# A change to a kernel

A Trainium2 kernel in raw Bass. Each change is traced through the code before it is run; then its result is given, and at the end why.

## The inputs

From the reference program:

~~~python
D_MODEL = 1024
BATCH = 1
SEQ = 512
DEPTH = 2
N_MIXERS = 2
N_DN_LAYERS = (DEPTH + 1) // 2
N_MLA_LAYERS = DEPTH // 2
DN_NK = 8
DN_NV = 16
DN_DK = 128
DN_DV = 128
DN_K_DIM = DN_NK * DN_DK
DN_V_DIM = DN_NV * DN_DV
DN_CONV_CH = 2 * DN_K_DIM + DN_V_DIM
DN_IN = DN_CONV_CH + DN_V_DIM + 4 * DN_NV
DN_CONV_W = 5
DN_CONV_PAD = DN_CONV_W // 2
DN_CHUNK = 64
MLA_H = 8
MLA_NOPE = 128
MLA_ROPE = 64
MLA_V = 128
MLA_QR = 384
MLA_KVR = 256
MLA_IN = MLA_QR + MLA_KVR + MLA_ROPE
MLA_ROPE_THETA = 10000.0
MLA_QBLOCK = 128
N_EXPERTS = 16
N_GROUPS = 4
EXPERTS_PER_GROUP = N_EXPERTS // N_GROUPS
TOP_K = 2
D_FF_EXPERT = 256
DEEPNORM_ALPHA = (2 * DEPTH) ** 0.25
DEEPNORM_BETA = (8 * DEPTH) ** -0.25
LN_EPS = 1e-5
RMS_EPS = 1e-6
kernel_name = "hybrid_deltanet_mla_grouped_moe_deepnorm"
~~~

The reference program's inputs, by name, type and shape:

~~~text
x: float32 [1, 512, 1024]
positions: int32 [1, 512]
dn_w_in: float32 [1, 1024, 6208]
dn_conv_w: float32 [1, 5, 4096]
dn_a_log: float32 [1, 2, 16]
dn_dt_bias: float32 [1, 2, 16]
dn_norm_w: float32 [1, 128]
dn_w_out: float32 [1, 2048, 1024]
mla_w_in: float32 [1, 1024, 704]
mla_q_norm: float32 [1, 384]
mla_w_qb: float32 [1, 384, 1536]
mla_kv_norm: float32 [1, 256]
mla_w_kvb: float32 [1, 256, 2048]
mla_w_out: float32 [1, 1024, 1024]
ln1_g: float32 [2, 1024]
ln1_b: float32 [2, 1024]
ln2_g: float32 [2, 1024]
ln2_b: float32 [2, 1024]
router_w: float32 [1024, 16]
router_bias: float32 [16]
moe_w_gate: float32 [2, 16, 1024, 256]
moe_w_up: float32 [2, 16, 1024, 256]
moe_w_down: float32 [2, 16, 256, 1024]
~~~

## The kernel

This version passes the check below. Parts that the changes do not touch are left out, as marked.

~~~python
from contextlib import ExitStack
import numpy as np
import concourse.bass as bass
from concourse import mybir
ALU = mybir.AluOpType
ACT = mybir.ActivationFunctionType
AX = mybir.AxisListType
F32 = mybir.dt.float32
P = 128
D = 1024
SEQ = 512
TT = SEQ // P
# ... lines 13 to 20 left out
LEVELS, BASE = 7, 4
BLK = 1 << BASE
NL = LEVELS - BASE
NEG_EG, EG, BETA, COEF, EGL, GRAW = range(6)
C_ID, C_ONE, C_TF, C_TB, C_SF, C_SB = (P * n for n in range(6))
C_LEV = 6 * P
C_JLT = C_LEV + NL * P
# ... lines 28 to 38 left out
def constants():
# ... lines 40 to 47 left out
    for l in range(BASE, LEVELS):
        b = 1 << l
        at = C_LEV + (l - BASE) * P
# ... lines 51 to 68 left out
        self.at, self.per, self.before, last = {}, {}, {}, {}
        for name, bank in names:
# ... lines 71 to 74 left out
def phase(nc, ctx, prefix="", left=None, behind=()):
# ... lines 76 to 79 left out
            nc.all_engine_barrier()
        else:
            left.extend(made)
    def sem(name):
        made.append(nc.alloc_semaphore(name=prefix + name))
        return made[-1]
    ctx.callback(end)
    return sem
PROJECT = [("proj0", 0), ("proj1", 1), ("proj2", 0), ("proj3", 1)]
PREPARE = [("tr0", 4), ("tr1", 5), ("tr2", 6), ("tr3", 7)]
TURN_O = [("oT0", 6), ("oT1", 7)]
OUTPUT = [(f"y{n}", n % 2) for n in range(8)]
GATES = [("z0", 0), ("z1", 1)]
OUTPUT_EARLY, OUTPUT_LATE = [(f"y{n}", 0) for n in range(4)], [(f"y{n}", n % 2) for n in range(4, 8)]
PREPARE_LATE = [("kT", 2), ("qT", 3), ("KK", 2), ("KQ", 3)]
def dn_uses(following, projecting, earlier):
    last = not following
    names = OUTPUT[:4] if last else OUTPUT_EARLY * earlier
    if last:
        names += OUTPUT[4:]
# ... lines 100 to 106 stand in the diff
    for s in range(4):
        for d in range(2):
            if s:
                names.append((f"kq{s}{d}", 4 + d))
            names += [(f"w{s}{d}", 2 + d), (f"os{s}{d}", 6 + d)]
    names += TURN_O
    if projecting:
        names += PROJECT
    if last:
        names += [(f"end{n}", n % 2) for n in range(8)]
    return Uses(names)
def backwards(row):
    (step, count), = row.ap[1:]
    return bass.AP(row.tensor, row.offset + step * (count - 1), [list(row.ap[0]), [-step, count]])
def head_zero(n):
    return isinstance(n, int) and n == 0
def rsqrt(nc, t, pool, out, x, eps, added, count):
    row = lambda at: t["const"][:, at:at + out.shape[-1]]
    nc.gpsimd.tensor_tensor(out, x, row(eps), ALU.add).then_inc(added, 1)
    pool.wait_ge(added, count)
    return nc.gpsimd.tensor_tensor(out, out, row(C_HALF), ALU.pow)
def delta_net(nc, t, dram):
# ... lines 129 to 132 left out
    ident, ones = c[:, C_ID:C_ID + P], c[:, C_ONE:C_ONE + P]
    tri = [c[:, C_TF:C_TF + P], c[:, C_TB:C_TB + P]]
    after = [c[:, C_SF:C_SF + P], c[:, C_SB:C_SB + P]]
    before = [after[1], after[0]]
    with ExitStack() as ctx:
        def sb(name, shape):
            return ctx.enter_context(nc.sbuf_tensor(name, shape, F32))
        sem = phase(nc, ctx)
# ... lines 141 to 147 left out
        A, X = (t["wd"][:, 1, f].rearrange("p (c t n) -> p c t n", c=2, t=TT) for f in range(2))
        kq_sq = X.rearrange("p c t n -> p c (t n)")
# ... lines 150 to 153 left out
        sq = sb("sq", [P, 2, SEQ])
        kq = sb("kq", [P, 2, TT, P])
        kqT = sb("kqT", [P, 2, TT, P])
        v, zs, W = (t["late"][:, at * D:(at + 1) * D].rearrange("p (a b n) -> p a b n", a=a, n=P) for at, a in enumerate((2, TT, 2)))
# ... lines 158 to 161 left out
        TU = [[forms[:, dd, 1 - dd if which else dd] for dd in range(2)] for which in range(2)]
# ... lines 163 to 165 left out
        raw_blk, S = sb("raw_blk", [P, BLK, BLK]), sb("S", [P, BLK, BLK])
# ... lines 167 to 177 left out
        bvec = sb("bvec", [P, 2, 2 * NV])
        wba = sb("wba", [P, KD, 4 * NV])
        ba = oT[:, 0, 0:2].rearrange("p a (b g) -> p (a b) g", g=4 * NV)
        cols = tapr[0:4 * KD, 0]
        tmp = A[:, 0].rearrange("p t n -> p (t n)").rearrange("p (f t g) -> p f t g", f=4, t=TT)
        full = [sem(f"dn_full{b}") for b in range(8)]
        ident_in, small_in, ba_in = sem("ident_in"), sem("small_in"), sem("ba_in")
        w_in = [sem(f"w_in{n}") for n in range(4)]
        z_in, taps_in = sem("z_in"), sem("taps_in")
        o_in = [sem(f"o_in{n}") for n in range(2)]
        link, alink = sem("dve_link"), sem("act_link")
        xT_ready = sem("xT_ready")
        gates_ready, raw_ready, beta_ready = sem("gates_ready"), sem("raw_ready"), sem("beta_ready")
        sums_ready = sem("sums_ready")
        gb_ready, span_ready, dec_ready, at_ready, qkd_ready = (sem(n) for n in ("gb_ready", "span_ready", "dec_ready", "at_ready", "qkd_ready"))
        turned_gates, gates_kept, first_spans_in, spans_in, later_in, decay_ready = (sem(n) for n in ("turned_gates", "gates_kept", "first_spans_in", "spans_in", "later_in", "decay_ready"))
        T_ready, U_ready = sem("T_ready"), sem("U_ready")
        rows_in, beta_kept, beta_in, forms_zero = (sem(n) for n in ("rows_in", "beta_kept", "beta_in", "forms_zero"))
        A_kept, blocks_in, solve_step, T_solved, T_kept = (sem(n) for n in ("A_kept", "blocks_in", "solve_step", "T_solved", "T_kept"))
        T_in, moved = sem("T_in"), sem("moved")
# ... lines 198 to 204 stand in the diff
        osq_ready, oss_ready, og_ready, oT_ready, y_ready = (sem(n) for n in ("osq_ready", "oss_ready", "og_ready", "oT_ready", "y_ready"))
        tap_ready, first_tap_ready, res_scaled = sem("tap_ready"), sem("first_tap_ready"), sem("res_scaled")
        zeroed, zero_filled = sem("zeroed"), sem("zero_filled")
        rs_ready, kq_rs_ready = sem("rs_ready"), sem("kq_rs_ready")
        rs_added, kq_rs_added = sem("rs_added"), sem("kq_rs_added")
        cols_in, cols_turned, weighted, weights_summed = (sem(n) for n in ("cols_in", "cols_turned", "weighted", "weights_summed"))
        weights = wba[:].rearrange("p k (j e) -> p k j e", e=NE)
        rows = Arrival(nc, t, sb, sem, 0, summed=lambda n: (y_ready, 1 + 8 * (NK - 1) + n + 1), part_banks=(2, 3))
        zeros = t["gains"][0:CAP, 1, 1]
        kq_next, kqT_next = (t["gains"][:, 0, at].rearrange("p (c t n) -> p c t n", c=2, t=TT) for at in range(2))
        v_next = t["gains"][:, 1, 0].rearrange("p (c t n) -> p c t n", c=2, t=TT)
        def keys_of(n):
            return (kq, kqT, v) if head_zero(n) else (kq_next, kqT_next, v_next)
        earlier = {0: 2, 1: 2, 2: 2, 3: 1, 4: 4, 5: 4, 6: 1, 7: 1}
        base = {b: n + FIRST_HEAD.per.get(b, 0) for b, n in earlier.items()}
        def read_of(name, i):
            h = i + 1
            if name[:-1] in ("tr", "proj", "z", "y", "oT", "end"):
                n = int(name[-1])
                if name[:-1] == "tr":
                    return (v_ready, h * 2 + n - 1) if n >= 2 else (kq_ready, h * 2 + 2 - n)
                return {"proj": (conv_ready, (h + 1) * 4 + n + 1), "z": (zs_ready, i * 2 + n + 1),
                        "y": (y_ready, 1 + (i - 1) * 8 + n + 1), "end": (y_ready, 1 + i * 8 + n + 1), "oT": (oT_ready, 1 + i * 2 + n + 1)}[name[:-1]]
            if name in ("kT", "qT"):
                return kqT_ready, h * 2 + (1 if name == "kT" else 2)
            if name in ("KK", "KQ"):
                return (at_ready if name == "KK" else mask_ready), h * 2 + 2
            a, b = int(name[-2]), int(name[-1])
            if name[0] in "XYV":
                per = 2 * NL - 2 * (name[0] == "Y")
                return {"X": xm_ready, "Y": T_ready, "V": U_ready}[name[0]], i * per + (a - BASE) * 2 + b + 1
            if name[:2] == "kq":
                return oq_ready, i * 6 + (a - 1) * 2 + b + 1
            if name[0] == "w":
                return vn_ready, i * 8 + a * 2 + b + 1
            return o_step, 1 + i * 8 + a * 2 + b + 1
        def last_read(uses, b, i):
            if b < 2:
                return (y_ready, 1 + (NK - 2) * 8) if uses is LAST else (conv_ready, (i + 1) * 4 + 3 + b)
            if head_zero(i):
                return {2: (at_ready, 2), 3: (mask_ready, 2), 4: (kq_ready, 2), 5: (kq_ready, 1), 6: (v_ready, 1), 7: (v_ready, 2)}[b]
            if b < 4:
                return vn_ready, (i - 1) * 8 + 6 + b - 1
            return (oq_ready, (i - 1) * 6 + 4 + b - 3) if b < 6 else (oT_ready, 1 + (i - 1) * 2 + b - 5)
        def nth(uses, name, i):
            b, k = uses.at[name]
            if uses is FIRST_HEAD:
                return b, earlier[b] + k
            if uses is FIRST:
                return b, base[b] + k
            done = base[b] + FIRST.per.get(b, 0)
            if uses is MAIN:
# ... lines 257 to 259 left out
        def merged(which, h, l, tt=None):
            b = 1 << l
            one, other = (TU[which][dd][:, h, 0] for dd in range(2))
# ... lines 263 to 277 left out
        def _(sp):
            x_dram = dram["x"][0].rearrange("(t p) n -> p t n", p=P)
            sp.dma_start(ident, dram["const"][:, C_ID:C_ID + P]).then_inc(ident_in, 16)
# ... lines 281 to 287 left out
            def load_w(n, late):
                at = (lambda off, w: slice(off, off + w)) if isinstance(n, int) else (lambda off, w: bass.ds(off, w))
                for ct in range(4):
                    off = [n * P, K_OFF + n * P, V_OFF + n * 2 * P, V_OFF + n * 2 * P + P][ct]
                    if late:
                        sp.wait_ge(conv_ready, (n - 1) * 4 + ct + 1)
                    sp.dma_start(wqkv[:, ct], w_dram[:, :, at(off, P)]).then_inc(w_in[ct], 16)
            def load_z(n, late):
                at = (lambda off, w: slice(off, off + w)) if isinstance(n, int) else (lambda off, w: bass.ds(off, w))
                if late:
                    sp.wait_ge(zs_ready, n * 2)
                sp.dma_start(wz[:], w_dram[:, :, at(Z_OFF + n * 2 * P, 2 * P)]).then_inc(z_in, 16)
            def load_spans(n):
                at = slice(2 * n, 2 * n + 2) if isinstance(n, int) else bass.ds(2 * n, 2)
                sp.wait_ge(dec_ready, n * 2)
                for d in range(2):
                    by_head = spans.rearrange("p (h d) n -> p h d n", d=2)
                    sp.dma_start(by_head[:, :, d], t["gate_rows"][d * NV:(d + 1) * NV][at].partition_broadcast(P)).then_inc(spans_in, 16)
# ... lines 306 to 313 left out
                    sp.dma_start(raw_blk[d * 64:d * 64 + 64].rearrange("p r c -> p (r c)"), t["A_rows"]).then_inc(blocks_in, 16)
            def place_solved(n):
                sp.wait_ge(T_solved, n + 1)
                sp.dma_start(t["T_rows"].rearrange("f q n -> q f n"), T_blk[:].rearrange("p f r c -> p f (r c)")).then_inc(T_kept, 16)
                sp.wait_ge(T_kept, (n + 1) * 16)
                sp.wait_ge(forms_zero, n + 1)
                for b in range(P // BLK // 2):
                    place_blocks(sp, b)
            def solve_blocks(n):
                take_blocks(n)
                place_solved(n)
            load_w(0, False)
            tap_rows = cw_dram.rearrange("j (c n) -> (j c) n", n=P)
            sp.dma_start(tapr[:, 0], tap_rows[0:P]).then_inc(taps_in, 16)
            sp.dma_start(tapr[0:4 * NK, 1], tap_rows[P:5 * 4 * NK]).then_inc(taps_in, 16)
            for d in range(2):
                mask = dram["const"][:, (C_SB, C_SF)[d]:(C_SB, C_SF)[d] + P].rearrange("p (a n) -> p a n", a=1).to_broadcast([P, TT, P])
                sp.dma_start(later[:, d].rearrange("p (t n) -> p t n", t=TT), mask).then_inc(later_in, 16)
            sp.dma_start(c[:, C_ROW:], dram["const"][:, C_ROW:]).then_inc(rows_in, 16)
            load_z(0, False)
# ... lines 334 to 349 stand in the diff
                solve_blocks(n + 1)
                load_z(n + 1, True)
            for j, (name, layer) in enumerate((("ln1_g", 0), ("ln1_b", 0), ("ln1_g", 1), ("ln1_b", 1))):
                sp.dma_start(cols[j * KD:(j + 1) * KD], dram[name][layer].rearrange("(k p) -> k p", p=P)).then_inc(cols_in, 16)
                sp.dma_start(t["gain_cols"][:, layer, j % 2].rearrange("p (c a) -> p c a", a=2), dram[name][layer].rearrange("(c p a) -> p c a", p=P, a=2)).then_inc(t["gain_cols_in"], 16)
            sp.wait_ge(conv_ready, NK * 4)
            load_gate_up(sp, t, dram, 0, 0)
            take_blocks(NK - 1)
            sp.wait_ge(v_ready, NK * 2)
            sp.wait_ge(kq_ready, NK * 2)
            sp.wait_ge(dec_ready, NK * 2)
            load_gate_up(sp, t, dram, 0, 1)
            place_solved(NK - 1)
            load_z(NK - 1, True)
            sp.wait_ge(moved, (NK - 1) * 3)
            load_rows_of_norm(sp, t, dram, 0)
            sp.wait_ge(zero_filled, 32)
            load_rows_of_norm(sp, t, dram, 1)
            sp.wait_ge(qkd_ready, NK * 4)
            load_gate_up(sp, t, dram, 0, 2)
            sp.wait_ge(U_ready, NK * 2 * NL)
# ... lines 371 to 377 left out
        def _(pe):
# ... lines 379 to 390 left out
            for n in range(8):
# ... lines 392 to 397 left out
                for k in range(4):
                    mm = pe.transpose(ps[b][:, k * P:(k + 1) * P], res[:, tt, (half * 4 + k) * P:(half * 4 + k + 1) * P], ident)
# ... lines 400 to 415 left out
            def log_sums():
# ... lines 417 to 422 left out
                for tt in range(TT):
                    mm = pe.transpose(ps[6][0:2 * NV, tt * P:(tt + 1) * P], gt[:, GRAW, tt], ident)
                mm.then_inc(full[6], 1)
                for tt in range(TT):
                    mm = pe.transpose(ps[7][0:2 * NV, tt * P:(tt + 1) * P], gt[:, BETA, tt], ident)
                mm.then_inc(full[7], 1)
            def turn_taps():
                pe.wait_ge(taps_in, 32)
                pe.wait_ge(ba_ready, 1)
                pe.transpose(ps[2][:, 0:P], tapr[:, 0], ident)
                pe.transpose(ps[2][:, P:5 * 4 * NK], tapr[0:4 * NK, 1], ident[0:4 * NK, 0:4 * NK]).then_inc(full[2], 1)
# ... lines 434 to 456 left out
            def prepare(uses, i, n):
                pe.wait_ge(silu_ready, n * 4 + 2)
                for ct in (1, 0, 2, 3):
# ... lines 460 to 462 left out
                    for tt in range(TT):
                        mm = pe.transpose(bank[:, tt * P:(tt + 1) * P], conv[:, ct, tt * P:(tt + 1) * P], ident)
                    done(mm, uses, f"tr{ct}")
            def turn_kq(uses, i, n):
                for ct, name in ((1, "kT"), (0, "qT")):
                    pe.wait_ge(kq_ready, n * 2 + (1 if ct else 2))
                    bank = begin(uses, name, i)
                    for tt in range(TT):
                        mm = pe.transpose(bank[:, tt * P:(tt + 1) * P], keys_of(n)[0][:, ct, tt], ident)
# ... lines 472 to 479 left out
            def body(i, uses):
# ... lines 481 to 492 left out
                if earlier:
                    for n in range(4 if following else 8):
                        fill.append((uses, "y", i, i - 1, n))
                def filler(n=1):
                    for _ in range(n):
                        if fill:
                            one = fill.pop(0)
                            for h in range(2):
                                project_out(*one, h)
                if not following:
                    pe.wait_ge(cols_in, 64)
                    pe.wait_ge(*last_read(uses, 2, i))
                    pe.matmul(ps[2][:, 0:4 * KD], cols[:], ident[0:4 * KD, 0:4 * KD], start=True, stop=True).then_inc(cols_turned, 1)
                    filler(4)
                    pe.wait_ge(weighted, 1)
                def make_x(l, h):
                    if l == BASE:
                        pe.wait_ge(T_in, (i + 1) * 16 * P // BLK)
                    else:
                        pe.wait_ge(T_ready, i * (2 * NL - 2) + (l - BASE - 1) * 2 + h + 1)
                    bank = begin(uses, f"X{l}{h}", i)
                    for tt in range(TT):
# ... lines 515 to 523 stand in the diff
                    for tt in range(TT):
                        mm = pe.matmul(bank[:, tt * P:(tt + 1) * P], X[:, h, tt], W[:, h, tt], start=True, stop=True)
                    done(mm, uses, f"V{l}{h}")
# ... lines 527 to 541 stand in the diff
                    for n in range(4, 8):
                        if n == 6:
                            turn_kq(uses, i, i + 1)
                        if earlier:
                            for h in range(2):
                                project_out(uses, "y", i, i - 1, n, h)
                    scores(uses, i, i + 1)
                pe.wait_ge(z_in, (i + 1) * 16)
                for step in range(4):
                    for d in range(2):
                        tt = 3 - step if d else step
                        if step:
                            pe.wait_ge(S_ready, i * 6 + (step - 1) * 2 + d + 1)
                            bank = begin(uses, f"kq{step}{d}", i)
                            S2 = St[:, d].rearrange("p h n -> p (h n)")
                            pe.matmul(bank[:, 0:256], kqT[:, 1, tt], S2, start=True, stop=True)
                            mm = pe.matmul(bank[:, 256:512], kqT[:, 0, tt], S2, start=True, stop=True)
                            done(mm, uses, f"kq{step}{d}")
                    make_z(step, (0, KD - 2 if step < 3 else KD))
                    for d in range(2):
# ... lines 562 to 564 left out
                        else:
                            pe.wait_ge(U_ready, i * 2 * NL + 2 * NL)
# ... lines 567 to 587 left out
                def turn_o():
                    banks = [begin(uses, f"oT{h}", i) for h in range(2)]
                    for n, tiles in enumerate(((1, 2), (0, 3))):
                        pe.wait_ge(og_ready, i * 2 + n + 1)
                        for h in range(2):
                            for tt in tiles:
                                mm = pe.transpose(banks[h][:, tt * P:(tt + 1) * P], zs[:, tt, h], ident)
# ... lines 595 to 637 left out
        def _(act):
            def got(uses, name, i):
                b, n = nth(uses, name, i)
                act.wait_ge(full[b], n + 1)
                return ps[b]
            act.sem_inc(oT_ready, 1)
            for n in range(8):
# ... lines 645 to 647 left out
                act.copy(xT[:, half * 4:half * 4 + 4, tt * P:(tt + 1) * P], ps[b][:].rearrange("p (k n) -> p k n", k=4)).then_inc(xT_ready, 1)
            act.wait_ge(full[2], 1)
            act.copy(ba.rearrange("p t g -> p (t g)"), ps[2][:, 0:256]).then_inc(ba_ready, 1)
# ... lines 651 to 662 left out
            def middle_tap(uses, i, n, ct):
                bank = got(uses, f"proj{ct}", i)
# ... lines 665 to 678 left out
            def take_gates(n):
# ... lines 680 to 682 left out
                act.copy(gb[:], fields[:, :, :, 2 * n:2 * n + 2] if isinstance(n, int) else fields[:, :, :, bass.ds(2 * n, 2)]).then_inc(gb_ready, 1)
            def prepare(uses, i, n):
                for ct in (1, 0):
                    bank = got(uses, f"tr{ct}", i)
                    if not head_zero(n):
                        act.wait_ge(ss_ready, n * 2)
                        act.wait_ge(U_ready, n * 2 * NL)
                    act.activation(kq_sq[:, ct], bank[:], ACT.Square).then_inc(sq_ready, 1)
                for h in range(2):
                    bank = got(uses, f"tr{2 + h}", i)
                    act.mul(keys_of(n)[2][:, h].rearrange("p t n -> p (t n)"), bank[:], 0.5).then_inc(v_ready, 1)
            def prepare_late(uses, i, n):
                for ct, name in ((1, "kT"), (0, "qT")):
                    bank = got(uses, name, i)
                    act.copy(keys_of(n)[1][:, ct].rearrange("p t n -> p (t n)"), bank[:]).then_inc(kqT_ready, 1)
# ... lines 698 to 702 left out
            def move_keys(n):
                act.wait_ge(v_ready, n * 2 + 2)
                act.wait_ge(kqT_ready, n * 2 + 2)
                act.wait_ge(kq_ready, n * 2 + 2)
                for to, of in ((kqT, kqT_next), (v, v_next), (kq, kq_next)):
                    act.copy(to.rearrange("p c t n -> p (c t n)"), of.rearrange("p c t n -> p (c t n)")).then_inc(moved, 1)
            def window(uses, i, n):
                middle_tap(uses, i, n, 0)
                for ct in range(1, 4):
                    middle_tap(uses, i, n, ct)
                    act_silu(n, ct - 1)
                    if ct == 2:
                        place_half(n - 1)
            def body(i, uses):
                following, projecting = uses is not LAST, uses in (FIRST, MAIN)
                def z_tanh(n):
                    bank = got(uses, f"z{n}", i)
                    act.wait_ge(oss_ready, 1 + i * 2)
                    act.activation(sq[:, n], bank[:], ACT.Tanh, scale=0.5).then_inc(zt_ready, 1)
                for l in range(BASE, LEVELS):
                    for h in range(2):
                        if l > BASE:
                            act.wait_ge(U_ready, i * 2 * NL + 2 * (l - BASE) - 2 + h + 1)
# ... lines 726 to 731 stand in the diff
                    decays(i + 1)
                    prepare(uses, i, i + 1)
                    prepare_late(uses, i, i + 1)
                def square_o(n):
                    act.wait_ge(o_step, 1 + i * 8 + 6 + 2 * n)
                    act.wait_ge(zs_ready, i * 2 + n + 1)
                    act.activation(sq[:, n].rearrange("p (t m) -> p t m", t=2), z_pair(o, n), ACT.Square).then_inc(osq_ready, 1)
                for step in range(4):
                    if step == 3:
                        square_o(0)
                    for d in range(2):
                        tt = 3 - step if d else step
                        bank = got(uses, f"w{step}{d}", i)
                        if step < 3:
                            for h in range(2):
                                ins = act.mul(vs[:, d, h], bank[:, h * P:(h + 1) * P], gb[:, COEF * TT + tt, d, h:h + 1])
                            ins.then_inc(vs_ready, 1)
                        act.copy(vn[:, d].rearrange("p h n -> p (h n)"), bank[:, 0:2 * P]).then_inc(vn_ready, 1)
                    if step == 1:
                        z_tanh(0)
# ... lines 752 to 758 left out
                def take_o():
                    for h in range(2):
                        bank = got(uses, f"oT{h}", i)
# ... lines 762 to 801 left out
        def _(pool):
# ... lines 803 to 875 left out
            nc.gpsimd.dma_start(t["gate_rows"], W[0:2 * NV, 0].rearrange("p t n -> p (t n)")).then_inc(gates_kept, 16)
# ... lines 877 to 881 left out
            nc.gpsimd.dma_start(t["beta_rows"], W[0:2 * NV, 1].rearrange("p t n -> p (t n)")).then_inc(beta_kept, 16)
# ... lines 883 to 903 left out
        def _(dve):
# ... lines 905 to 909 left out
            def got(uses, name, i):
                b, n = nth(uses, name, i)
                dve.wait_ge(full[b], n + 1)
                return ps[b]
# ... lines 914 to 940 left out
            nc.vector.tensor_copy(W[0:2 * NV, 0].rearrange("p t n -> p (t n)"), ps[6][0:2 * NV]).then_inc(turned_gates, 1)
            dve.wait_ge(full[7], 1)
            nc.vector.tensor_copy(W[0:2 * NV, 1].rearrange("p t n -> p (t n)"), ps[7][0:2 * NV]).then_inc(turned_gates, 1)
# ... lines 944 to 954 left out
            def convolve(uses, i, n, ct, first=False, taps_of=(2, 0, 1, 3, 4)):
# ... lines 956 to 961 left out
                else:
                    bank = got(uses, f"proj{ct}", i)
# ... lines 964 to 991 left out
            def key_sums(n):
                for done, ct in enumerate((1, 0)):
                    dve.wait_ge(sq_ready, n * 2 + done + 1)
                    nc.vector.tensor_reduce(kq_ss[:, ct * TT:(ct + 1) * TT], kq_sq[:, ct].rearrange("p (t n) -> p t n", t=TT), AX.X, ALU.add).then_inc(ss_ready, 1)
# ... lines 996 to 1004 left out
            def mask_scores(uses, i, n):
                by_tile = lambda bank: bank[:].rearrange("p (t n) -> p t n", t=TT)
                bank = got(uses, "KK", i)
# ... lines 1008 to 1010 left out
                bank = got(uses, "KQ", i)
# ... lines 1012 to 1025 left out
            def body(i, uses):
# ... lines 1027 to 1033 left out
                if earlier:
                    for n, slot in enumerate((3, 5, 7, 9)):
                        jobs.setdefault(slot, []).append(lambda n=n: add_output("y", n if following else 4 + n))
# ... lines 1037 to 1041 left out
                def add_output(name, n):
                    bank = got(uses, f"{name}{n}", i)
                    tt, half = (n // 2, n % 2) if name == "end" else (n % TT, n // TT)
                    y = res[:, tt, half * 512:(half + 1) * 512]
                    nc.vector.tensor_tensor(y, y, bank[:], ALU.add).then_inc(y_ready, 1)
                def weight_rows():
                    dve.wait_ge(t["router_in"], 32)
                    dve.wait_ge(cols_turned, 1)
                    w = t["router_w"].rearrange("p k (j e) -> p k j e", j=1).to_broadcast([P, KD, 4, NE])
                    by = ps[2][:, 0:4 * KD].rearrange("p (j k e) -> p k j e", k=KD, e=1).to_broadcast([P, KD, 4, NE])
                    nc.vector.tensor_tensor(weights, w, by, ALU.mult).then_inc(weighted, 1)
                def centre_weights():
                    dve.wait_ge(weights_summed, 1)
                    dve.wait_ge(weighted, 1)
                    for layer in range(2):
                        total = ps[3][:, 32 * layer:32 * layer + NE].rearrange("p (k e) -> p k e", k=1).to_broadcast([P, KD, NE])
                        nc.vector.scalar_tensor_tensor(out=t["route_w"][:, layer], in0=total, scalar=-1.0 / D, in1=weights[:, :, 2 * layer], op0=ALU.mult, op1=ALU.add).then_inc(t["route_ready"], 1)
                    nc.vector.tensor_copy(t["route_c"][:], ps[3][:, 0:4 * NE].rearrange("p (l j e) -> p l j e", l=2, j=2)[:, :, 1]).then_inc(t["route_ready"], 1)
                def mask_x(l, h):
                    bank = got(uses, f"X{l}{h}", i)
                    at = C_LEV + (l - BASE) * P
                    m = c[:, at:at + P].rearrange("p (o a) -> p o a", o=1).to_broadcast([P, TT, P])
                    nc.vector.tensor_tensor(X[:, h], bank[:].rearrange("p (t n) -> p t n", t=TT), m, ALU.mult).then_inc(xm_ready, 1)
                def update(which, l, h):
                    bank = got(uses, f"{'YV'[which]}{l}{h}", i)
                    change = bank[:].rearrange("p (a e b) -> p a e b", e=2, b=1 << l)
                    nc.vector.tensor_tensor(merged(which, h, l), merged(which, h, l), change, ALU.subtract).then_inc(U_ready if which else T_ready, 1)
                def z_silu(n):
                    dve.wait_ge(zt_ready, i * 2 + n + 1)
                    b = uses.at[f"z{n}"][0]
                    by_tile = lambda a: a.rearrange("p (t m) -> p t m", t=2)
                    nc.vector.scalar_tensor_tensor(out=z_pair(zs, n), in0=by_tile(sq[:, n]), scalar=1.0, in1=by_tile(ps[b][:]), op0=ALU.add, op1=ALU.mult).then_inc(zs_ready, 1)
                between("window")
                for l in range(BASE, LEVELS):
                    slot = 4 * (l - BASE)
                    for h in range(2):
# ... lines 1078 to 1087 stand in the diff
                    if earlier:
                        for n in range(4, 8):
                            add_output("y", n)
                    mask_scores(uses, i, i + 1)
                def gate_o(n):
                    dve.wait_ge(zs_ready, i * 2 + n + 1)
                    dve.wait_ge(o_step, 1 + i * 8 + 6 + 2 * n)
                    nc.vector.tensor_tensor(z_pair(zs, n), z_pair(zs, n), z_pair(o, n), ALU.mult)
                    dve.wait_ge(osq_ready, i * 2 + n + 1)
                    return nc.vector.tensor_reduce(ss[:, 4 * n:4 * n + 4], sq[:, n].rearrange("p (t m) -> p t m", m=P), AX.X, ALU.add)
                for st in range(4):
                    for d in range(2):
                        tt = 3 - st if d else st
                        if st:
                            bank = got(uses, f"kq{st}{d}", i)
                            for h in range(2):
                                ins = nc.vector.scalar_tensor_tensor(out=r[:, d, h], in0=bank[:, h * P:(h + 1) * P], scalar=gb[:, NEG_EG * TT + tt, d, h:h + 1],
                                                                     in1=v[:, h, tt], op0=ALU.mult, op1=ALU.add)
                            ins.then_inc(r_ready, 1)
                            if st >= 2:
# ... lines 1108 to 1118 left out
                    for d in range(2):
                        tt = 3 - st if d else st
                        bank = got(uses, f"os{st}{d}", i)
# ... lines 1122 to 1168 left out
            links.update(base=links["k"], per=DN_DVE_STEPS, k=0)
            def heads(i, uses):
                links.update(i=i, k=0)
# ... lines 1172 to 1191 left out
def load_rows_of_norm(sp, t, dram, which):
    gain, bias, layer = NORMS[which]
    sp.dma_start(t["gains"][:, which % 2, 0], dram[gain][layer].partition_broadcast(P)).then_inc(t["gain_in"][which], 16)
    sp.dma_start(t["gains"][:, which % 2, 1], dram[bias][layer].partition_broadcast(P)).then_inc(t["gain_in"][which], 16)
class Arrival:
    def __init__(self, nc, t, sb, sem, which, banks=(4, 5, 6), summed=None, part_banks=()):
        self.nc, self.t, self.which, self.banks, self.summed, self.part_banks = nc, t, which, banks, summed, part_banks
        self.g, self.b = t["gains"][:, which % 2, 0], t["gains"][:, which % 2, 1]
        self.mv, self.rstd, self.neg = sb(f"row_mv{which}", [P, TT, 2]), sb(f"row_rstd{which}", [P, TT]), sb(f"row_neg{which}", [P, TT])
        if summed:
            self.parted, self.kept = sem(f"parted{which}"), sem(f"kept{which}")
        self.stats_ready, self.spread_ready, self.rstd_added, self.rstd_ready, self.centred, self.normed, self.turned, self.xT_ready, self.logits, self.weighed = (
            sem(f"{n}{which}") for n in ("stats_ready", "spread_ready", "rstd_added", "rstd_ready", "centred", "normed", "turned", "xT_ready_again", "logits", "weighed"))
# ... lines 1205 to 1211 left out
    def apply(self, dve, tt, ahead=1):
# ... lines 1213 to 1219 left out
        if tt == 0:
            dve.wait_ge(self.t["gain_in"][self.which], 32)
# ... lines 1222 to 1231 left out
        for tt in range(TT):
            self.root(pool, tt)
    def turn(self, pe, tt):
        ps, ident = self.t["ps"], self.t["const"][:, C_ID:C_ID + P]
        if not self.summed:
            pe.wait_ge(self.normed, tt + 1)
        for half in range(2):
# ... lines 1239 to 1243 left out
            for k in range(4):
                mm = pe.transpose(ps[self.banks[n % of]][:, k * P:(k + 1) * P], self.t["res"][:, tt, (half * 4 + k) * P:(half * 4 + k + 1) * P], ident)
# ... lines 1246 to 1248 left out
    def route_parts(self, pe, tt):
# ... lines 1250 to 1253 left out
        for k in range(KD):
# ... lines 1255 to 1257 left out
            two = self.t["route_w"][:, self.which // 2, k - (n == 3):k - (n == 3) + 2].rearrange("p k e -> p (k e)")
# ... lines 1259 to 1262 left out
        mm = pe.matmul(self.t["ps"][7][:, tt * NE:(tt + 1) * NE], self.t["xT"][:, 0, tt * P:(tt + 1) * P], self.t["const"][:, C_SUM:C_SUM + 16], start=True, stop=True)
        if tt == TT - 1:
            mm.then_inc(self.logits, 1)
    def keep(self, act, tt):
        act.wait_ge(self.parted, tt + 1)
        act.copy(self.t["xT"][:, 0, tt * P:(tt + 1) * P], self.part(tt)).then_inc(self.kept, 1)
    def take(self, act, tt):
        for half in range(2):
# ... lines 1271 to 1273 left out
            act.copy(self.t["xT"][:, half * 4:half * 4 + 4, tt * P:(tt + 1) * P], bank[:].rearrange("p (k n) -> p k n", k=4)).then_inc(self.xT_ready, 1)
    def on_scalar(self, act):
        for tt in range(TT):
# ... lines 1277 to 1283 left out
    def weigh(self, dve):
# ... lines 1285 to 1288 left out
        shift = self.t["route_c"][:, self.which // 2].rearrange("p (a e) -> p a e", a=1).to_broadcast([P, TT, NE])
# ... lines 1290 to 1335 left out
class LastRows(Arrival):
# ... lines 1337 to 1344 left out
    def apply_sums(self, dve, tt):
        rows, ahead = self.t["res"][:, tt], min(1, TT - 1 - tt)
        if tt == 0:
            dve.wait_ge(self.t["gain_in"][self.which], 32)
# ... lines 1349 to 1360 left out
        sem = phase(nc, ctx, "last_", behind=t["left"][2])
# ... lines 1362 to 1418 left out
def mixture(nc, t, dram, which, layer, name):
    c, ps, res, xT = t["const"], t["ps"], t["res"], t["xT"]
    ident = c[:, C_ID:C_ID + P]
    with ExitStack() as ctx:
# ... lines 1423 to 1435 left out
        route_and_run(nc, t, dram, which, layer, name, locals())
def route_and_run(nc, t, dram, which, layer, name, m):
    c, ps, res, xT = t["const"], t["ps"], t["res"], t["xT"]
    ident, ones, before = c[:, C_ID:C_ID + P], c[:, C_ONE:C_ONE + P], c[:, C_SB:C_SB + P]
# ... lines 1440 to 1443 left out
    with ExitStack() as ctx:
        def sb(n, shape, dt=F32):
            return ctx.enter_context(nc.sbuf_tensor(f"{name}_{n}", shape, dt))
        sem = phase(nc, ctx, name + "_", left=t["left"][which])
        rb, decay = t["router_b"], t["gate_exp"]
        gain, shift = (t["gains"][:, which % 2, n] for n in range(2))
# ... lines 1450 to 1546 left out
        def _(pe):
            def keep_going(products):
                for _ in range(products):
                    pe.matmul(ps[7][:], ident, c[:, 0:512], start=True, stop=True)
# ... lines 1551 to 1558 left out
            def turn_rows(j):
# ... lines 1560 to 1563 left out
                for k in range(KD):
                    mm = pe.transpose(ps[k // 4][:, k % 4 * P:(k % 4 + 1) * P], columns(x_rows[:, r], k), ident)
# ... lines 1566 to 1579 left out
            def turn_hidden(j):
                pe.wait_ge(hid_ready, j + 1)
                for f in range(2):
                    mm = pe.transpose(ps[3][:, f * P:(f + 1) * P], hid[:, f * P:(f + 1) * P], ident)
# ... lines 1584 to 1600 left out
            def turn_gates(q):
                pe.wait_ge(gates_made, q + 1)
                for tt in range(TT):
                    mm = pe.transpose(ps[6 + q][:, tt * P:(tt + 1) * P], hot[:, tt], ident)
# ... lines 1605 to 1631 left out
            with pe.If(many):
                with pe.Fori(0, EXTRA) as n:
                    pe.wait_ge(x_block_in, (n + 1) * 64)
                    for k in range(KD):
                        mm = pe.transpose(ps[k // 4][:, k % 4 * CAP:(k % 4 + 1) * CAP], columns(x_rows[0:CAP, 0], k), ident[0:CAP, 0:CAP])
# ... lines 1637 to 1642 left out
                    for f in range(2):
                        mm = pe.transpose(ps[3][:, f * CAP:(f + 1) * CAP], hid[0:CAP, f * P:(f + 1) * P], ident[0:CAP, 0:CAP])
# ... lines 1645 to 1651 left out
                    for tt in range(TT):
                        mm = pe.transpose(ps[6][0:CAP, tt * P:(tt + 1) * P], hot[:, tt, 0:CAP], ident)
# ... lines 1654 to 1662 left out
        def _(act):
# ... lines 1664 to 1677 left out
            def results(j):
# ... lines 1679 to 1682 left out
                act.copy(y_rows[r][:, 0:512], ps[4][:]).then_inc(y_ready[0], 1)
# ... lines 1684 to 1689 left out
            def keep_gates(q):
                act.wait_ge(gatesT_full, q + 1)
                act.copy(late_gates(t, q), ps[6 + q][:]).then_inc(gatesT_kept, 1)
# ... lines 1693 to 1723 left out
        def _(dve):
# ... lines 1725 to 1730 left out
            def losses(values, n, count):
# ... lines 1732 to 1739 left out
                step(nc.vector.tensor_reduce(count, beat[:, 0:n].rearrange("p g i j -> p (g i) j"), AX.X, ALU.add))
# ... lines 1741 to 1744 left out
            step(nc.vector.tensor_reduce(gs[:].rearrange("p t g -> p (t g)"), w[:].rearrange("p t (g e) -> p (t g) e", e=4), AX.X, ALU.add))
# ... lines 1746 to 1751 left out
            step(nc.vector.tensor_reduce(total[:], w[:], AX.X, ALU.add))
# ... lines 1753 to 1772 left out
            step(nc.vector.tensor_reduce(base[:], below[:], AX.X, ALU.add))
# ... lines 1774 to 1777 left out
            nc.vector.tensor_reduce(total[:], moved[:], AX.X, ALU.add)
            step(nc.vector.tensor_reduce(slot2[:, 0], moved[:], AX.X, ALU.max))
# ... lines 1780 to 1787 left out
            for k in range(2):
# ... lines 1789 to 1791 left out
                step(nc.vector.tensor_reduce(gate2[:, k], moved[:], AX.X, ALU.add))
# ... lines 1793 to 1796 left out
            step(nc.vector.tensor_reduce(owner_f[:], below[:, 0:EXTRA], AX.X, ALU.add))
# ... lines 1798 to 1805 left out
            def residual(tt):
                if tt == 0:
                    dve.wait_ge(scattered, 16 * 2 * TT)
                    dve.wait_ge(t["gain_in"][which], 32)
# ... lines 1810 to 1888 left out
NH, NOPE, ROPE, QR, KVR = 8, 128, 64, 384, 256
# ... lines 1890 to 1898 left out
def latent_attention(nc, t, dram):
    c, ps, res, xT = t["const"], t["ps"], t["res"], t["xT"]
    ident = c[:, C_ID:C_ID + P]
# ... lines 1902 to 1904 left out
    with ExitStack() as ctx:
        def sb(n, shape, dt=F32):
            return ctx.enter_context(nc.sbuf_tensor(f"mla_{n}", shape, dt))
        sem = phase(nc, ctx, "mla_", left=t["left"][1])
        W = QR + KVR + ROPE
        spare = t["wgu"][:, 3].rearrange("p a k f -> p (a k f)")
        w_in, h = t["mla_w_in"], spare[:, 0:TT * W].rearrange("p (t n) -> p t n", t=TT)
# ... lines 1912 to 1918 left out
        ckvT = spare[:, TT * W:TT * W + KKV * SEQ].rearrange("p (k n) -> p k n", k=KKV)
# ... lines 1920 to 2010 left out
        def _(pe):
            def turn_queries(tt):
                pe.wait_ge(h_ready, tt + 1)
                for k in range(KQ_):
                    mm = pe.transpose(ps[2 + tt][:, k * P:(k + 1) * P], h[:, tt, k * P:(k + 1) * P], ident)
                mm.then_inc(cqT_full, 1)
            def turn_keys(pair):
                pe.wait_ge(h_ready, TT)
                pe.wait_ge(kv_normed, 2 * pair + 2)
                for n in range(2):
                    for k in range(KKV):
                        at = (n * KKV + k) * P
                        mm = pe.transpose(ps[pair][:, at:at + P], h[:, 2 * pair + n, QR + k * P:QR + (k + 1) * P], ident)
# ... lines 2024 to 2050 left out
            for tt in range(TT):
                mm = pe.transpose(ps[2][:, tt * P:(tt + 1) * P], kr[:, tt].rearrange("p a n -> p (a n)"), ident)
            mm.then_inc(krT_full, 1)
            def turn_rotary():
                pe.wait_ge(qr_ready, TT)
                for b, bank in enumerate(TURN_ROTARY):
                    if bank == 0:
                        pe.wait_ge(kv_ready, 3)
                    for n in range(4):
                        mm = pe.transpose(ps[bank][:, n * P:(n + 1) * P], qr_all[:, 2 * b + n // 2, 2 * (n % 2):2 * (n % 2) + 2].rearrange("p a n -> p (a n)"), ident)
# ... lines 2061 to 2090 left out
            def body(i, uses):
# ... lines 2092 to 2106 left out
                for n in range(TT):
                    pe.wait_ge(p_ready, 4 * i + n + 1)
                    bank = begin(f"T{n}")
                    for k in range(TT):
                        mm = pe.transpose(bank[:, k * P:(k + 1) * P], p[:, n, k * P:(k + 1) * P], ident)
# ... lines 2112 to 2173 left out
        def _(act):
# ... lines 2175 to 2185 left out
            for tt in range(TT):
# ... lines 2187 to 2193 left out
                for half in range(2):
                    ins = act.copy(h[:, tt, half * 352:(half + 1) * 352], ps[(2 * tt + half + 2) % 8][:, 0:352])
# ... lines 2196 to 2213 left out
            act.copy(krT[:], ps[2][:]).then_inc(krT_ready, 1)
            def got(uses, name, i):
                b, n = nth(uses, name, i)
                act.wait_ge(full[b], n + 1)
                return ps[b]
            def take(uses, i, names):
                for name in names:
                    out = {"qn": qnT[:], "kn": knT[:], "v": v[:].rearrange("p t n -> p (t n)")}[name]
                    act.copy(out, got(uses, name, i)[:]).then_inc(kv_ready, 1)
            def body(i, uses):
# ... lines 2224 to 2229 left out
                for n in (0, 2):
                    bank = got(uses, f"T{n}", i)
                    act.copy(pT[:, :, n * P:(n + 1) * P], bank[:].rearrange("p (k n) -> p k n", k=TT)).then_inc(pT_ready[0], 1)
                if uses is not LAST:
                    take(uses, i, ("kn",))
                act.copy(oT[:], got(uses, "pv", i)[:]).then_inc(oT_ready, 1)
# ... lines 2236 to 2238 left out
            for b, bank in enumerate(TURN_ROTARY):
                act.wait_ge(qrT_full, b + 1)
                act.copy(qrT_all[:, 2 * b:2 * b + 2].rearrange("p h n -> p (h n)"), ps[bank][:]).then_inc(qrT_kept, 1)
# ... lines 2242 to 2247 left out
        def _(dve):
# ... lines 2249 to 2297 left out
            def got(uses, name, i):
                b, n = nth(uses, name, i)
                dve.wait_ge(full[b], n + 1)
                return ps[b]
# ... lines 2302 to 2305 left out
            def body(i, uses):
                for n in range(TT):
                    bank = got(uses, f"S{n}", i)
                    step(nc.vector.tensor_reduce(mx[:, n:n + 1], bank[:], AX.X, ALU.max))
                    nc.vector.tensor_scalar(nb[:, n:n + 1], mx[:, n:n + 1], row_scale[:, 1, n:n + 1], None, ALU.mult).then_inc(nb_ready, 1)
                if uses is not FIRST:
                    for n in range(8):
                        got(uses, f"y{n}", i)
# ... lines 2314 to 2319 left out
                for n in (1, 3):
                    bank = got(uses, f"T{n}", i)
# ... lines 2322 to 2335 left out
            state.update(per=per)
            def round_(i, uses):
                state.update(i=i, k=0)
# ... lines 2339 to 2355 left out
def program(nc, dram, out):
    with ExitStack() as ctx:
        t = {
            "const": ctx.enter_context(nc.sbuf_tensor("masks", [P, C_ALL], F32)),
# ... lines 2360 to 2374 left out
            "wd": ctx.enter_context(nc.sbuf_tensor("wd", [P, RING, 2, D], F32)),
# ... lines 2376 to 2383 left out
            "late": ctx.enter_context(nc.sbuf_tensor("late", [P, LATE * (D + SEQ)], F32)),
# ... lines 2385 to 2413 left out
~~~

## The check

Each version is built for the chip and then run in the instruction-level simulator with its race detector on. The run must end, and the outputs must be finite and agree with the reference within bounds. A version can fail by a data race, a semaphore race, a deadlock, NaN or inf, wrong values, a read of memory that it has not written, or a refusal by the build. The simulator fills memory that was never written with NaN and refuses most reads of bytes that still belong to an earlier tile.

## Change 1, to the kernel above

~~~diff
--- before.py
+++ after.py
@@ -100,7 +100,9 @@
     for l in range(BASE, LEVELS):
         names += [(f"X{l}{h}", 4 + h) for h in range(2)]
         for h in range(2):
-            names += [(f"Y{l}{h}", 6 + h)] * (l < LEVELS - 1) + [(f"V{l}{h}", 2 + h)]
+            names.append((f"V{l}{h}", 2 + h))
+        if l < LEVELS - 1:
+            names += [(f"Y{l}{h}", 6 + h) for h in range(2)]
     if following:
         names += PREPARE + OUTPUT_LATE * earlier + PREPARE_LATE
     names += GATES
@@ -198,7 +200,7 @@
         taps_kept, taps_ready, conv_ready, th_ready, silu_ready = (sem(n) for n in ("taps_kept", "taps_ready", "conv_ready", "th_ready", "silu_ready"))
         sq_ready, ss_ready, kq_ready, kqT_ready, v_ready = (sem(n) for n in ("sq_ready", "ss_ready", "kq_ready", "kqT_ready", "v_ready"))
         mask_ready = sem("mask_ready")
-        xm_ready, W_ready = sem("xm_ready"), sem("W_ready")
+        xm_ready, W_ready, V_kept = sem("xm_ready"), sem("W_ready"), sem("V_kept")
         zt_ready, zs_ready = sem("zt_ready"), sem("zs_ready")
         r_ready, vs_ready, vn_ready, S_ready, o_step = (sem(n) for n in ("r_ready", "vs_ready", "vn_ready", "S_ready", "o_step"))
         oq_ready, ba_ready, dve_sums = sem("oq_ready"), sem("ba_ready"), sem("dve_sums")
@@ -334,16 +336,16 @@
             load_w(1, True)
             load_spans(1)
             solve_blocks(0)
-            load_w(2, True)
-            load_spans(2)
-            solve_blocks(1)
-            load_z(1, True)
             sp.wait_ge(zeroed, 1)
             sp.dma_start(t["router_w"], dram["router_w"].rearrange("(k p) e -> p k e", p=P)).then_inc(t["router_in"], 16)
             sp.dma_start(t["router_b"][:], dram["router_bias"].partition_broadcast(P)).then_inc(t["router_in"], 16)
             for rows, n in ((t["slots_x"], BLOCKS), (t["slots_y"][FETCHED * P:], 1)):
                 blocks = rows.rearrange("(b p) n -> p b n", p=CAP)
                 sp.dma_start(blocks, zeros.rearrange("p (a n) -> p a n", a=1).to_broadcast([CAP, n, D])).then_inc(zero_filled, 16)
+            load_w(2, True)
+            load_spans(2)
+            solve_blocks(1)
+            load_z(1, True)
             with sp.Fori(1, NK - 2) as n:
                 load_w(n + 2, True)
                 load_spans(n + 2)
@@ -515,9 +517,10 @@
                         mm = pe.matmul(bank[:, tt * P:(tt + 1) * P], A[:, h, tt], merged(0, h, l, tt), start=True, stop=True)
                     done(mm, uses, f"X{l}{h}")
                 def make_y(l, h):
+                    pe.wait_ge(V_kept, i * (2 * NL - 2) + 2 * (l - BASE) + h + 1)
                     bank = begin(uses, f"Y{l}{h}", i)
                     for tt in range(TT):
-                        mm = pe.matmul(bank[:, tt * P:(tt + 1) * P], W[:, h, tt], X[:, h, tt], start=True, stop=True)
+                        mm = pe.transpose(bank[:, tt * P:(tt + 1) * P], sq[:, h, tt * P:(tt + 1) * P], ident)
                     done(mm, uses, f"Y{l}{h}")
                 def make_v(l, h):
                     bank = begin(uses, f"V{l}{h}", i)
@@ -527,15 +530,14 @@
                 for l in range(BASE, LEVELS):
                     make_x(l, 0)
                     make_x(l, 1)
-                    if l > BASE:
-                        filler()
                     for h in range(2):
                         pe.wait_ge(xm_ready, i * 2 * NL + 2 * (l - BASE) + h + 1)
                         pe.wait_ge(W_ready, i * 2 * NL + 2 * (l - BASE) + h + 1)
-                        if l < LEVELS - 1:
-                            make_y(l, h)
                         make_v(l, h)
                     if l < LEVELS - 1:
+                        filler()
+                        for h in range(2):
+                            make_y(l, h)
                         filler()
                 if following:
                     prepare(uses, i, i + 1)
@@ -726,6 +728,12 @@
                         elif h == 0:
                             act.wait_ge(T_in, (i + 1) * 16 * P // BLK)
                         act.copy(W[:, h].rearrange("p t (a e b) -> p (t a) e b", e=2, b=1 << l), merged(1, h, l)).then_inc(W_ready, 1)
+                    if l < LEVELS - 1:
+                        for h in range(2):
+                            bank = got(uses, f"V{l}{h}", i)
+                            if l > BASE:
+                                act.wait_ge(T_ready, i * (2 * NL - 2) + 2 * (l - BASE) - 2 + h + 1)
+                            act.copy(sq[:, h], bank[:]).then_inc(V_kept, 1)
                     if following and l == BASE + 1:
                         act_silu(i + 1, 3)
                 if following:
@@ -1078,10 +1086,11 @@
                         mask_x(l, h)
                         between(slot + h)
                     for h in range(2):
-                        if l < LEVELS - 1:
-                            update(0, l, h)
                         update(1, l, h)
                         between(slot + 2 + h)
+                    if l < LEVELS - 1:
+                        for h in range(2):
+                            update(0, l, h)
                 if following:
                     key_sums(i + 1)
                     normalise(uses, i, i + 1)
~~~

### Trace

1. The diff, hunk by hunk.
- Hunk 1: `dn_uses` lists V{l}0, V{l}1 (banks 2, 3) before Y{l}0, Y{l}1 (banks 6, 7); Y still only for l < 6.
- Hunk 2: new semaphore `V_kept`.
- Hunk 3: on SP, `load_w(2)`, `load_spans(2)`, `solve_blocks(1)`, `load_z(1)` move behind the `zeroed` wait, the router loads and the zero fills.
- Hunk 4: `make_y` waits on `V_kept` and becomes four transposes of `sq[:, h]` into bank 6+h.
- Hunk 5: PE order per level: X0, X1, V0, V1, filler, Y0, Y1, filler.
- Hunk 6: ScalarE copies bank V{l}{h} into `sq[:, h]`, increments `V_kept`, waits on `T_ready` for l > BASE.
- Hunk 7: VectorE order: `update(1, l, 0/1)` first, then `update(0, l, 0/1)`.

2. Constants. LEVELS = 7, BASE = 4, NL = 3; l runs 4, 5, 6; `2 * NL - 2` = 4. Per bank, the order of names is unchanged by hunk 1: banks 2, 3 see V4, V5, V6; banks 6, 7 see Y4, Y5. The numbers that `nth` forms per bank keep their values.

3. Counts of `V_kept`. ScalarE increments for l = 4, 5 and h = 0, 1: four per head. PE waits `i * 4 + 2 * (l - 4) + h + 1`: head 0 gives 1, 2, 3, 4; head 3 gives 13 to 16; head 7 gives 29 to 32. All increments come from one engine in the order l, h, so each value names one copy. The count agrees.

4. Counts of `T_ready` and `U_ready`. `update(0)` still runs for l = 4, 5 in order h = 0, 1; `update(1)` for l = 4, 5, 6. `read_of` gives Y: `i * 4 + (a - 4) * 2 + b + 1`, V: `i * 6 + (a - 4) * 2 + b + 1`, both still right. ScalarE's new wait at l = 5 is `i * 4 + h + 1`, met by `update(0, 4, h)`, which follows `got(Y4h)`, so the transposes of level 4 have finished reading `sq[:, h]` before the level 5 copy overwrites it.

5. Do the values agree? A matmul forms lhsT.T @ rhs. Old Y = W.T @ X per tile; V = `matmul(bank, X[:, h, tt], W[:, h, tt])` = X.T @ W. The transpose of V is W.T @ X, which is Y. `sq` is [128, 2, 512] fp32, so `sq[:, h]` holds one bank of 512 columns; the transpose reads SBUF and writes PSUM in fp32; ScalarE may read PSUM. Operands are legal and the arithmetic is equivalent.

6. Who reads bank V{l}{h} now? PE ends `make_v` with `done(mm, uses, f"V{l}{h}")`; its body is left out, and both `got` functions wait on `full[b]` reaching `n + 1` with `b, n = nth(uses, name, i)`. For head 0, l = 4, h = 0 the bank is 2.
- ScalarE: `bank = got(uses, f"V{l}{h}", i)`, no further wait as l = BASE, then `act.copy(sq[:, h], bank[:])`, all 128 partitions and 512 columns of bank 2.
- VectorE: `update(1, l, h)` does `got(uses, "V40", i)` and then `tensor_tensor(merged, merged, change, ALU.subtract)`, where `change` is the whole of bank 2.

7. Is either read ordered behind the other? VectorE's `update(1, l, h)` has one wait, `full[2 + h]`; `V_kept` is waited on only in `make_y` on PE. ScalarE's waits before the copy are `U_ready` at `i * 6 + 2 * (l - 4) - 2 + h + 1` (the previous level's update), `T_in`, `full[2 + h]` and, at l = 5, `T_ready` of level 4. None is the `U_ready` of this level's update. Indirectly: VectorE precedes the update by `mask_x(l, 0/1)` and `between`, and PE waited on `xm_ready` and `W_ready` before `make_v`, so both engines typically stand at the same `full[2]` value and are released by one increment. The jobs in `between` that are printed are `add_output`, on banks 0 and 1; others are left out, but they date from code without this copy. The Trainium skill, page "PSUM — Partial Sum Buffer", states that any two engines on one bank and quadrant at once raise a collision error, a ScalarE read against a VectorE read included, with wrong data for colliding readers. This is an unordered pair on banks 2 and 3, first at head 0, level 4, and again at levels 4 and 5 of every head.

8. Is the bank's reuse safe from the new reader? `read_of` for V names only `U_ready`. The next write to bank 2+h is V{l+1}{h}. PE runs `make_y(l, h)` in between, with `pe.wait_ge(V_kept, ...)` for exactly this copy, so the rewrite follows the copy's completion. After V5 comes V6, covered the same way; V6 has no ScalarE reader. Closed by that wait.

9. Other users of `sq`. In head i−1, `gate_o(n)` reduces `sq[:, n]` on VectorE after `square_o`. The level 4 copy of head i has no wait of its own against it. ScalarE runs `take_o` on banks oT, whose `turn_o` waited on `og_ready`, which comes later than `gate_o`; where `take_o` is called and `og_ready` raised is left out. Forward: `z_tanh(n)` writes `sq[:, n]` after `got(z{n})`; PE issues z after the Y5 transposes, and the same skill page says matmuls complete in program order, so those reads are done. Against ScalarE's own copy, the chain `V_kept`, Y5, z, `full` closes it.

10. Can the new orders lock? PE: X, V0, V1, filler, wait `V_kept`. ScalarE's copy needs V and `T_ready` of level l−1, which VectorE raises before `mask_x(l)`. `make_x(l + 1, h)` needs `T_ready` from `update(0, l, h)`, which needs only Y. The fillers write `y` into bank 0 (`OUTPUT_EARLY`): y0, y1 at level 4, y2, y3 at level 5. Slots 3, 5, 7, 9 add them. y1 needs slot 3, just after `update(1, 4, 1)`, needing only y0: met. y2 needs slot 5, after `mask_x(5, 1)`; y1 precedes X5: met. y3 needs slot 7, which needs y2, issued before Y5: met. Slot 9 follows X6. No cycle in the printed lines.

11. Hunk 3. SP now waits for `zeroed` before `load_w(2)`. The increment of `zeroed` is left out; a cycle would need it to depend on head 2's weights or `solve_blocks(1)`. The moved loads keep their own waits (`conv_ready`, `dec_ready`, `T_solved`, `zs_ready`), and their increments keep their order. `router_w` and the slot fills are issued earlier, still behind `zeroed`; earlier users of those bytes are not printed.

12. Weighing. Counts, values and bank reuse close in steps 3 to 5 and 8; no deadlock shows in step 10; hunk 3 and the old `sq` reads rest on unseen lines. The pair of step 7 is unordered on every schedule and is met in the first head: ScalarE's copy and VectorE's subtract read PSUM bank 2 after one shared wait. Both are reads, so a pass remains conceivable if the check looks only at writes, but by the skill's rule this is a bank conflict. The forecast is a failure as a data race of the PSUM bank kind.

Verdict before the run: it fails with a data race (chance of passing: 30 in 100).

### Result

The version failed with a data race.

~~~text
PsumBankConflict: PSUM bank conflict (core 0): DVE READ(bank2) and the earlier Activation READ(bank2) both use PSUM bank 2, partitions 0-31, and nothing orders them: the earlier instruction is Activation instruction #51 and engine DVE is only synchronized with Activation instructions through #49.
Prior Instruction I-2243 : ACT TensorCopy wait:S[dn_full2]>=5 out=[dt.float32@sq_set:[[1024, 128], [1, 512]]] in=[dt.float32@bank2_set:[[512, 128], [1, 512]]]  update:S[V_kept]++1
Current Instruction I-3575 : DVE TensorTensor wait:S[dn_full2]>=5 out=[dt.float32@wgu_set+13312:[[16384, 128], [32, 16], [1040, 2], [1, 16]]] in=[dt.float32@wgu_set+13312:[[16384, 128], [32, 16], [1040, 2], [1, 16]], dt.float32@bank2_set:[[512, 128], [1, 512]]] op=AluOpType.subtract  update:S[U_ready]++1
~~~

## Trying a fix

Step 7 found it. For head 0, V40 has b = 2 and n = 4, hence dn_full2 >= 5 on both lines: I-2243 is ScalarE's copy into sq, Activation #51, and I-3575 is update(1, 4, 0), ordered only through #49. The update must wait for that copy's V_kept count at levels 4 and 5.

~~~diff
--- before.py
+++ after.py
@@ -1073,4 +1073,6 @@
                 def update(which, l, h):
                     bank = got(uses, f"{'YV'[which]}{l}{h}", i)
+                    if which and l < LEVELS - 1:
+                        dve.wait_ge(V_kept, i * (2 * NL - 2) + 2 * (l - BASE) + h + 1)
                     change = bank[:].rearrange("p (a e b) -> p a e b", e=2, b=1 << l)
                     nc.vector.tensor_tensor(merged(which, h, l), merged(which, h, l), change, ALU.subtract).then_inc(U_ready if which else T_ready, 1)
~~~

The subtract now follows the copy on banks 2 and 3, and `U_ready` then covers both readers before the bank is rewritten. The counts are those of `make_y`, raised by one engine in order. The copy needs only V and the previous level's `T_ready`, both earlier than this update, so no cycle appears. Left-out lines still carry two risks: the level 4 copy against the previous head's reduction of `sq`, and the moved loads on SP. Chance of passing: 77 in 100.

The patched version passed the check.

The pass confirms that the added `V_kept` wait cures the fault and keeps the whole change; the patched version was not run on a chip. The wait also fixes which of the two reads goes first; the bank rule, as the check applies it, asks only that one is ordered after the other's completion, whichever comes first. "must wait": the copy could wait on `U_ready` instead. "needs only V": earlier ScalarE copies also wait on `T_in` and the previous level's `U_ready`. The moved SP loads were not tested alone.

## Why change 1 failed

The rule is stated both by the message and by the Trainium skill, page "PSUM — Partial Sum Buffer": two engines must not use one bank and quadrant at once, reads against reads included. On a chip an overlap of the two reads would do harm: that page reports an error status and wrong data for colliding readers. Before the change VectorE's subtract was the only printed reader of the V results, so no order between readers was needed.

The trace in hindsight. Step 7 decided it, on the readers set out in step 6. Step 10's filler order leaves out the last head, where `filler(4)` comes first and y4 to y7 follow in the level loop. Step 11's list of what could close a cycle leaves out `load_spans(2)` and `load_z(1)`, which were moved behind the `zeroed` wait too. The result settles the doubt of step 12: the check counts a read against a read. Step 6 rested on the left-out body of `done`, step 7 on unprinted jobs in `between`; the message's shared wait bears out the first, and its "nothing orders them" the second. Steps 9 and 11 rested on left-out lines (`take_o`, `og_ready`, `zeroed`); the patched version keeps the copy into `sq` and the moved loads, and the simulator found no fault there. The trace named no second fault, and the run of the patched version showed none.

To carry over. When a change adds a ScalarE or VectorE access to a PSUM bank and quadrant that the other engine already uses, check that one access is ordered after the other's completion, by a direct wait or a chain of waits, or that a second reader takes the SBUF copy; a shared wait on the matmul's semaphore alone leaves the two unordered.
